# A change to a kernel

A Trainium2 kernel in Tile for eight cores. Each change is traced through the code before it is run; then its result is given, and at the end why.

## The inputs

From the reference program:

~~~python
D_MODEL = 1024
BATCH = 1
SEQ = 128
DEPTH = 2
DEC_BATCH = 1
DEC_SEQ = 256
PAST_LEN = 128
GRID_W = 64
N_HEADS = 8
QK_NOPE = 64
QK_ROPE = 32
V_HEAD = 64
Q_LORA = 384
KV_LORA = 256
AXIS_ROPE = QK_ROPE // 2
ROPE_THETA = 10000.0
Q_BLOCK = 128
W_CONF = D_MODEL // 4
CONF_K = 31
W_SC = D_MODEL // 4
SC_K = 3
W_FN = D_MODEL // 4
FN_GROUPS = 4
FN_GROUP_W = W_FN // FN_GROUPS
N_BRANCH = 4
FF_HIDDEN = ((8 * D_MODEL // 3 + 255) // 256) * 256
EPS = 1e-6
OFF_QA = 0
OFF_KVA = OFF_QA + Q_LORA
OFF_CONF = OFF_KVA + KV_LORA + QK_ROPE
OFF_SC = OFF_CONF + 2 * W_CONF
OFF_FN = OFF_SC + 3 * W_SC
OFF_GATE = OFF_FN + W_FN
IN_COLS = OFF_GATE + N_BRANCH * D_MODEL
kernel_name = 'hybrid_mla_conv_fourier_diffusion_step'
_drawn_inputs = setup_float32
def setup_float32(seed: int = 0) -> dict:
    key = jax.random.key(0)
    ks = iter(jax.random.split(key, 40))
    def nrm(shape, scale):
        return jax.random.normal(next(ks), shape, jnp.float32) * scale
    def gain(shape):
        return 1.0 + nrm(shape, 0.02)
    d = D_MODEL
    return {
        'x_prompt': nrm((BATCH, SEQ, d), 1.0),
        'x_sample': nrm((DEC_BATCH, DEC_SEQ, d), 1.0),
        'cache_ckv': nrm((DEC_BATCH, DEPTH, PAST_LEN, KV_LORA), 1.0),
        'cache_krope': nrm((DEC_BATCH, DEPTH, PAST_LEN, QK_ROPE), 1.0),
        'c': nrm((DEC_BATCH, d), 1.0),
        'c_ctx': nrm((d,), 1.0),
        'w_ada': nrm((DEPTH, d, 6 * d), 0.5 * d ** -0.5),
        'b_ada': nrm((DEPTH, 6 * d), 0.01),
        'g_norm1': gain((DEPTH, d)),
        'g_norm2': gain((DEPTH, d)),
        'w_in': nrm((DEPTH, d, IN_COLS), d ** -0.5),
        'g_qa': gain((DEPTH, Q_LORA)),
        'w_qb': nrm((DEPTH, Q_LORA, N_HEADS * (QK_NOPE + QK_ROPE)), Q_LORA ** -0.5),
        'g_kva': gain((DEPTH, KV_LORA)),
        'w_kvb': nrm((DEPTH, KV_LORA, N_HEADS * (QK_NOPE + V_HEAD)), KV_LORA ** -0.5),
        'w_o_mla': nrm((DEPTH, N_HEADS * V_HEAD, d), (N_HEADS * V_HEAD) ** -0.5),
        'w_conf_dw': nrm((DEPTH, CONF_K, W_CONF), CONF_K ** -0.5),
        'b_conf_dw': nrm((DEPTH, W_CONF), 0.01),
        'g_conf_ln': gain((DEPTH, W_CONF)),
        'b_conf_ln': nrm((DEPTH, W_CONF), 0.01),
        'w_conf_pw': nrm((DEPTH, W_CONF, d), W_CONF ** -0.5),
        'w_sc_conv': nrm((DEPTH, SC_K, W_SC), SC_K ** -0.5),
        'w_sc_out': nrm((DEPTH, W_SC, d), W_SC ** -0.5),
        'w_fn': nrm((DEPTH, W_FN, d), W_FN ** -0.5),
        'w_out': nrm((DEPTH, d, d), d ** -0.5),
        'w_ffn_gate': nrm((DEPTH, d, FF_HIDDEN), d ** -0.5),
        'w_ffn_up': nrm((DEPTH, d, FF_HIDDEN), d ** -0.5),
        'w_ffn_down': nrm((DEPTH, FF_HIDDEN, d), FF_HIDDEN ** -0.5),
        'g_final': gain((d,)),
    }
def setup_float32(seed=0):
    import zlib
    import numpy as np
    out = dict(_drawn_inputs(seed))
    spreads = {}
    factors = {'cache_ckv': 5.12,
     'cache_krope': 8.0,
     'b_ada': 3.076,
     'g_norm1': 2.845,
     'g_norm2': 6.742,
     'g_qa': 8.0,
     'g_kva': 7.691,
     'b_conf_dw': 23.988,
     'g_conf_ln': 53.297,
     'b_conf_ln': 182.823,
     'g_final': 20.052}
    for name, (base, spread) in spreads.items():
        noise = np.random.default_rng([zlib.crc32(name.encode()), seed]).standard_normal(out[name].shape)
        drawn = base * np.exp(spread * noise) if base else spread * noise
        out[name] = __import__('jax').numpy.asarray(drawn.astype(out[name].dtype))
    for name, factor in factors.items():
        out[name] = (out[name] * factor).astype(out[name].dtype)
    return out
def setup_inputs():
    return {k: jnp.asarray(v).astype(jnp.bfloat16) for k, v in setup_float32(0).items()}
~~~

## The kernel

This version passes the check below. Parts that the changes do not touch are left out, as marked.

~~~python
import numpy as np
import ml_dtypes
import concourse.bass as bass
import concourse.tile as tile
from concourse import mybir
BF = mybir.dt.bfloat16
F32 = mybir.dt.float32
ALU = mybir.AluOpType
ACTF = mybir.ActivationFunctionType
AX = mybir.AxisListType
GROUPS = [list(range(8))]
EPS = 1e-6
ALL8 = ("core_a", "core_b", "hbm")
STREAMS = ("P", "S")
NTOK = {"P": 128, "S": 256}
COND = {"P": 0, "S": 1}
def input_shard_spec():
    return {
        "x_prompt": (None, ALL8, None),
        "x_sample": (None, ALL8, None),
        "c": (None, ALL8),
        "c_ctx": (ALL8,),
        "w_ada": (None, ALL8, None),
        "w_qb": (None, None, ALL8),
        "w_kvb": (None, None, ALL8),
        "w_o_mla": (None, None, ALL8),
        "w_conf_dw": (None, None, ALL8),
        "b_conf_dw": (None, ALL8),
        "w_conf_pw": (None, None, ALL8),
        "w_sc_conv": (None, None, ALL8),
        "w_sc_out": (None, None, ALL8),
        "w_fn": (None, None, ALL8),
        "w_ffn_gate": (None, None, ALL8),
        "w_ffn_up": (None, None, ALL8),
        "w_ffn_down": (None, ALL8, None),
    }
def _consts():
# ... lines 38 to 41 left out
    def add(name, arr):
        nonlocal off
        full = np.zeros((128, arr.shape[1]), np.float64)
        full[: arr.shape[0]] = arr
        cols[name] = (off, arr.shape[1])
        off += arr.shape[1]
        parts.append(full)
    add("ident", np.eye(128))
# ... lines 50 to 55 left out
    add("ident4", np.tile(np.eye(32), (4, 1)))
    for name, L in (("S", 256), ("P", 128)):
        k = np.arange(L)
        ang = 2 * np.pi * np.outer(k, k) / L
        for nm, m in (("c", np.cos(ang)), ("s", -np.sin(ang))):
            m = m / np.sqrt(L)
            m = m.reshape(L // 128, 128, L).transpose(1, 0, 2).reshape(128, -1)
            add("dft_" + nm + name, m)
    cb = np.concatenate(parts, 1).astype(bf)
    k = np.arange(64)
    ang = 2 * np.pi * np.outer(k, k) / 64
# ... lines 67 to 71 left out
    col_pos = np.tile(np.arange(64), rows).astype(np.float64)
    inv = 10000.0 ** (-np.arange(0, 16, 2) / 16.0)
    cosT = np.zeros((32, n))
    sinT = np.zeros((32, n))
    for a, pos in enumerate((row_pos, col_pos)):
        ang = pos[None, :] * inv[:, None]
        for hlf in range(2):
            r = slice(16 * a + 8 * hlf, 16 * a + 8 * hlf + 8)
            cosT[r] = np.cos(ang)
            sinT[r] = (-np.sin(ang)) if hlf == 0 else np.sin(ang)
    rope = np.ones((128, 2 * n))
    rope[64:96, :n] = cosT
    rope[96:128, :n] = sinT
    rope[0:32, n:] = cosT
    rope[32:64, n:] = sinT
    return cb, cols, f64, rope.astype(np.float32)
def kernel(tc, ins, outs):
    nc = tc.nc
    cb_np, ccols, f64_np, rope_np = _consts()
    cb_d = nc.inline_tensor(cb_np, name="cst_bf")
    f64_d = nc.inline_tensor(f64_np, name="cst_f64")
    rope_d = nc.inline_tensor(rope_np, name="cst_rope")
    pid = nc.sync.partition_id()
    with (
        tc.sbuf_pool(name="w", bufs=1) as wp,
        tc.sbuf_pool(name="act", bufs=1) as ap_,
        tc.sbuf_pool(name="tmp", bufs=1) as tp,
        tc.psum_pool(name="ps", bufs=8) as pp,
    ):
        pe, act, dve, pool, sp = nc.tensor, nc.scalar, nc.vector, nc.gpsimd, nc.sync
        def psum(dt=F32, name="ps"):
            return pp.tile([128, 512 if dt == F32 else 1024], dt, name=name, tag="ps")
        def mm(out, pairs):
            n = len(pairs)
            for i, (a, b) in enumerate(pairs):
                pe.matmul(out, a, b, start=(i == 0), stop=(i == n - 1))
        def xchg(stream, dst, src, **pat):
            with tc.collective(replica_groups=GROUPS, shared_outs=[dst], sems=1, stream=stream) as cc:
                (recv,) = cc.sems
                inc = cc.remote_dma_broadcast_einops(dst, src, remote_sem=recv, **pat)
                cc.wait_inc(recv, inc, acquire=[dst])
        x_tok = ap_.tile([48, 1024], BF, name="x_tok")
        sp.dma_start(out=x_tok[0:16, :], in_=ins["x_prompt"][0])
        sp.dma_start(out=x_tok[16:48, :], in_=ins["x_sample"][0])
        ccol = ap_.tile([128, 2], BF, name="ccol")
        act.dma_start(out=ccol[:, 0:1], in_=ins["c_ctx"].rearrange("(p o) -> p o", o=1))
        act.dma_start(out=ccol[:, 1:2], in_=ins["c"].rearrange("o p -> p o"))
        wada = {}
        wada[0, 0] = wp.tile([128, 2048], BF, name="wada0a", tag="wa")
        wada[0, 1] = wp.tile([128, 4096], BF, name="wada0b", tag="wb")
        wada[1, 0] = wp.tile([128, 2048], BF, name="wada1a", tag="wa")
        wada[1, 1] = wp.tile([128, 4096], BF, name="wada1b", tag="wb")
        sp.dma_start(out=wada[0, 0][:], in_=ins["w_ada"][0][:, 0:2048])
        cb = wp.tile([128, cb_np.shape[1]], BF, name="cb")
        nid = 128
        act.dma_start(out=cb[:, 0:nid], in_=cb_d[:, 0:nid])
        v1 = ap_.tile([96, 128], BF, name="v1")
        act.dma_start(out=v1[:], in_=ins["b_ada"].rearrange("l (q p) -> (l q) p", p=128))
        def C(name, rows=128):
            o, w = ccols[name]
            return cb[0:rows, o : o + w]
        ident = C("ident")
        W3 = {}
        Wg = {}
        for l in range(2):
            W3[l] = [wp.tile([128, 8, 128], BF, name=f"w3_{l}_{t}") for t in range(3)]
            Wg[l] = wp.tile([128, 8, 4, 128], BF, name=f"wg_{l}")
        def load_w3(l):
            w = ins["w_in"][l].rearrange("(k p) c -> p k c", p=128)
            A, B, Cc = W3[l]
            segs = [
                (A, 0, 48, 0 + pid * 48),
                (A, 48, 32, 384 + pid * 32),
                (A, 96, 32, 1184 + 256 + pid * 32),
                (Cc, 0, 32, 640),
                (B, 64, 32, 672 + pid * 32),
                (Cc, 64, 32, 672 + 256 + pid * 32),
                (B, 96, 32, 1184 + 512 + pid * 32),
                (Cc, 96, 32, 1184 + pid * 32),
                (B, 0, 64, 1952 + (pid // 2) * 64),
            ]
            pool.memset(A[:, :, 80:96], 0.0)
            for t, c0, wd, src in segs:
                sp.dma_start(out=t[:, :, c0 : c0 + wd], in_=w[:, :, bass.ds(src, wd)])
            s4 = Cc[:, :, 0:32].rearrange("p k (a h e) -> p k a h e", a=2, h=2)
            d4 = Cc[:, :, 32:64].rearrange("p k (a h e) -> p k a h e", a=2, h=2)
            for hh in range(2):
                pool.tensor_copy(d4[:, :, :, hh, :], s4[:, :, :, 1 - hh, :])
        def load_wg(l):
            w = ins["w_in"][l].rearrange("(k p) c -> p k c", p=128)
            for i in range(4):
                sp.dma_start(out=Wg[l][:, :, i, :], in_=w[:, :, bass.ds(2208 + 1024 * i + pid * 128, 128)])
        load_w3(0)
        v2 = ap_.tile([82, 128], BF, name="v2")
        dve.memset(v2[:], 0.0)
        q = act
        q.dma_start(out=v2[0:16, :], in_=ins["g_norm1"].rearrange("l (k p) -> (l k) p", p=128))
        q.dma_start(out=v2[16:32, :], in_=ins["g_norm2"].rearrange("l (k p) -> (l k) p", p=128))
        q = pool
        q.dma_start(out=v2[32:40, :], in_=ins["g_final"].rearrange("(k p) -> k p", p=128))
        for l in range(2):
            q.dma_start(
                out=v2[40 + 3 * l : 43 + 3 * l, :].rearrange("j (r p) -> j r p", p=16),
                in_=ins["g_qa"][l].rearrange("(r j p) -> j r p", j=3, p=16),
            )
            for base, nm in ((46, "g_kva"), (50, "g_conf_ln"), (54, "b_conf_ln")):
                q.dma_start(
                    out=v2[base + 2 * l : base + 2 * l + 2, :].rearrange("j (r p) -> j r p", p=16),
                    in_=ins[nm][l].rearrange("(r j p) -> j r p", j=2, p=16),
                )
            q.dma_start(
                out=v2[58 + 8 * l : 65 + 8 * l, :].rearrange("j (s c) -> j s c", s=4),
                in_=ins["w_conf_dw"][l][0:28, :].rearrange("(j s) c -> j s c", s=4),
            )
            q.dma_start(
                out=v2[65 + 8 * l : 66 + 8 * l, 0:96].rearrange("j (s c) -> j s c", s=3),
                in_=ins["w_conf_dw"][l][28:31, :].unsqueeze(0),
            )
        q.dma_start(out=v2[74:80, 96:128], in_=ins["w_sc_conv"].rearrange("l k c -> (l k) c"))
        q.dma_start(out=v2[80:82, 0:32], in_=ins["b_conf_dw"][:, :])
        ncb = cb_np.shape[1]
        act.dma_start(out=cb[:, nid:ncb], in_=cb_d[:, nid:ncb])
        rope = wp.tile([128, 512], F32, name="rope")
        act.dma_start(out=rope[:], in_=rope_d[:, :])
        ropeq = rope[:, 0:256]
        ropek = rope[0:64, 256:512]
        f64 = wp.tile([64, 64], BF, name="f64")
        Wq, Wkv, Wkvg, Wo, Wpw, Wsc, Wfn, Wout, Wfg, Wfu, Wfd = ({} for _ in range(11))
        cck, ckr, gkb = {}, {}, {}
        for l in range(2):
            Wq[l] = wp.tile([128, 3, 128], BF, name=f"wq{l}")
            Wkv[l] = wp.tile([128, 2, 128], BF, name=f"wkv{l}")
            Wkvg[l] = wp.tile([128, 2, 128], BF, name=f"wkvg{l}")
            Wo[l] = wp.tile([128, 4, 128], BF, name=f"wo{l}")
            Wpw[l] = wp.tile([128, 2, 128], BF, name=f"wpw{l}")
            Wsc[l] = wp.tile([128, 2, 128], BF, name=f"wsc{l}")
            Wfn[l] = wp.tile([128, 2, 128], BF, name=f"wfn{l}")
            cck[l] = ap_.tile([128, 256], BF, name=f"cck{l}")
            ckr[l] = ap_.tile([128, 64], BF, name=f"ckr{l}")
            gkb[l] = ap_.tile([128, 256], BF, name=f"gkb{l}")
        def load_jp(dst, src, j, ncol, q):
            sv = src.rearrange("(r j p) c -> j r p c", j=j, p=16)
            for jj in range(j):
                q.dma_start(out=dst[:, jj, 0:ncol], in_=sv[jj])
        def load_attn(l):
            load_jp(Wq[l], ins["w_qb"][l], 3, 96, sp)
            load_jp(Wkv[l], ins["w_kvb"][l], 2, 128, sp)
            sp.dma_start(out=cck[l][:], in_=ins["cache_ckv"][0, l])
            sp.dma_start(out=ckr[l][:, 0:32], in_=ins["cache_krope"][0, l])
            sp.dma_start(out=gkb[l][:], in_=ins["g_kva"][l].partition_broadcast(128))
        def load_br(l):
            load_jp(Wpw[l], ins["w_conf_pw"][l], 2, 128, sp)
            load_jp(Wsc[l], ins["w_sc_out"][l], 2, 128, sp)
            load_jp(Wfn[l], ins["w_fn"][l], 2, 128, sp)
            load_jp(Wo[l], ins["w_o_mla"][l], 4, 128, sp)
        def load_out(l):
            sp.dma_start(out=Wout[l][:], in_=ins["w_out"][l].rearrange("(k p) c -> p k c", p=128))
        def load_ffn(l):
            Wfd[l] = wp.tile([128, 3, 1024], BF, name=f"wfd{l}", tag="wfd")
            Wfu[l] = wp.tile([128, 8, 352], BF, name=f"wfu{l}", tag="wfu")
            Wfg[l] = wp.tile([128, 8, 352], BF, name=f"wfg{l}", tag="wfg")
            sp.dma_start(out=Wfg[l][:], in_=ins["w_ffn_gate"][l].rearrange("(k p) c -> p k c", p=128))
            sp.dma_start(out=Wfu[l][:], in_=ins["w_ffn_up"][l].rearrange("(k p) c -> p k c", p=128))
            sp.dma_start(
                out=Wfd[l][:, 0:2, :], in_=ins["w_ffn_down"][l][0:256, :].rearrange("(k p) c -> p k c", p=128)
            )
            sp.dma_start(out=Wfd[l][0:96, 2, :], in_=ins["w_ffn_down"][l][256:352, :])
        Wout[0] = wp.tile([128, 8, 1024], BF, name="wout0", tag="wout")
        load_attn(0)
        sp.dma_start(out=f64[:], in_=f64_d[:, bass.ds((pid % 2) * 64, 64)])
        load_wg(0)
        sp.dma_start(out=wada[0, 1][:], in_=ins["w_ada"][0][:, 2048:6144])
        load_br(0)
        load_out(0)
        load_ffn(0)
        load_w3(1)
        load_attn(1)
        load_wg(1)
        load_br(1)
        sp.dma_start(out=wada[1, 0][:], in_=ins["w_ada"][1][:, 0:2048])
        sp.dma_start(out=wada[1, 1][:], in_=ins["w_ada"][1][:, 2048:6144])
        ones_col = ap_.tile([128, 4], BF, name="ones_col")
        dve.memset(ones_col[:, 0:1], 1.0 / 1024)
        dve.memset(ones_col[:, 1:2], 0.25)
        dve.memset(ones_col[:, 2:4], 1.0 / 256)
        cneg = ap_.tile([128, 128], BF, name="cneg")
        dve.memset(cneg[:], -1.0 / 256)
        ones_bf = ap_.tile([128, 128], BF, name="ones_bf")
        dve.memset(ones_bf[:], 1.0)
        ones_f = ap_.tile([128, 128], F32, name="ones_f")
        dve.memset(ones_f[:], 1.0)
        mhalf = ap_.tile([128, 4], F32, name="mhalf")
        dve.memset(mhalf[:], -0.5)
        epsq = ap_.tile([128, 4], F32, name="epsq")
        dve.memset(epsq[:], EPS)
        dve.memset(epsq[:].rearrange("p (t o) -> p t o", o=2)[:, :, 0], 96 * EPS)
        ident_f = ap_.tile([32, 32], F32, name="ident_f")
# ... lines 269 to 272 left out
        for k in range(8):
            pe.transpose(pxv[:, k, :], x_tok[0:48, 128 * k : 128 * k + 128], ident[0:48, 0:48])
        for s, o in (("P", 0), ("S", 16)):
            nt = NTOK[s] // 8
            xs[s] = ap_.tile([128, 8, nt], F32, name=f"x0{s}")
            dve.tensor_copy(xs[s][:], pxv[:, :, o : o + nt])
        cth = ap_.tile([128, 2], F32, name="cth")
        act.activation(cth[:], ccol[:], ACTF.Tanh, scale=0.5)
        csil2 = ap_.tile([128, 2], F32, name="csil2")
        dve.scalar_tensor_tensor(csil2[:], cth[:], 1.0, ccol[:], ALU.add, ALU.mult)
        csil = ap_.tile([128, 2], BF, name="csil")
        dve.tensor_scalar(csil[:], csil2[:], 0.5, None, ALU.mult)
        pv = psum(BF)
        pe.transpose(pv[:, 0:96], v1[:], ident[0:96, 0:96])
        badaT = ap_.tile([128, 96], F32, name="badaT")
        dve.tensor_copy(badaT[:], pv[:, 0:96])
        pv2 = psum(BF)
        pe.transpose(pv2[:, 0:82], v2[:], ident[0:82, 0:82])
        vT = ap_.tile([128, 82], F32, name="vT")
        dve.tensor_copy(vT[:], pv2[:, 0:82])
        mod = [ap_.tile([128, 48, 2], F32, name=f"mod{l}") for l in range(2)]
        def mods(l, q0, q1, tag):
            nq = q1 - q0
            pm = psum()
            for i in range(nq):
                wt, c0 = (wada[l, 0], 128 * (q0 + i)) if q0 + i < 16 else (wada[l, 1], 128 * (q0 + i - 16))
                pe.matmul(pm[:, 2 * i : 2 * i + 2], wt[:, c0 : c0 + 128], csil[:], start=True, stop=True)
            msrc = ap_.tile([128, 2 * nq], F32, name=f"msrc{tag}")
            dve.tensor_copy(msrc[:], pm[:, 0 : 2 * nq])
            mdst_ = ap_.tile([128, 768], F32, name=f"mdst{tag}", tag="mdst")
            mdst = mdst_[:, 0 : 16 * nq].rearrange("p (r f) -> p r f", r=8)
            xchg("M", mdst, msrc[:], repeat="R p f -> S p R f")
            red = ap_.tile([128, 2 * nq], F32, name=f"mred{tag}")
            dve.tensor_reduce(red[:], mdst.rearrange("p r f -> p f r"), AX.X, ALU.add)
            dve.tensor_tensor(
                mod[l][:, q0:q1, :],
                red[:].rearrange("p (q o) -> p q o", o=2),
                badaT[:, 48 * l + q0 : 48 * l + q1].unsqueeze(2).to_broadcast([128, nq, 2]),
                ALU.add,
            )
        def gmul(l, which):
            gm = ap_.tile([128, 8, 2], F32, name=f"gm{which}_{l}")
            sc = 8 if which == 1 else 32
            gcol = vT[:, (0 if which == 1 else 16) + 8 * l : (0 if which == 1 else 16) + 8 * l + 8]
            dve.scalar_tensor_tensor(
                gm[:], mod[l][:, sc : sc + 8, :], 1.0, gcol.unsqueeze(2).to_broadcast([128, 8, 2]), ALU.add, ALU.mult
            )
            return gm
        def ghalf(l, which):
            g = ap_.tile([128, 8, 2], F32, name=f"gh{which}_{l}")
            o = 16 if which == 1 else 40
            dve.tensor_scalar(g[:], mod[l][:, o : o + 8, :], 0.5, None, ALU.mult)
            return g
        GM1, GM2, GH1, GH2 = {}, {}, {}, {}
        mods(0, 0, 16, "0a")
        GM1[0] = gmul(0, 1)
        CW, SCW = {}, {}
        U4, SB = {}, {}
        kctx, vctx = {}, {}
        def prep(l):
            w8 = ap_.tile([128, 8], F32, name=f"w8_{l}")
            dve.tensor_scalar(w8[:], vT[:, 58 + 8 * l : 66 + 8 * l], 0.5, None, ALU.mult)
            CW[l] = wp.tile([128, 8, 32], BF, name=f"cw{l}")
            pool.tensor_tensor(
                CW[l][:],
                C("ident4").unsqueeze(1).to_broadcast([128, 8, 32]),
                w8[:].unsqueeze(2).to_broadcast([128, 8, 32]),
                ALU.mult,
            )
            SCW[l] = wp.tile([128, 3, 32], BF, name=f"scw{l}")
            pool.tensor_tensor(
                SCW[l][96:128],
                C("ident4")[96:128].unsqueeze(1).to_broadcast([32, 3, 32]),
                vT[96:128, 74 + 3 * l : 77 + 3 * l].unsqueeze(2).to_broadcast([32, 3, 32]),
                ALU.mult,
            )
            s4 = Wq[l][:, :, 64:96].rearrange("p k (a h e) -> p k a h e", a=2, h=2)
            d4 = Wq[l][:, :, 96:128].rearrange("p k (a h e) -> p k a h e", a=2, h=2)
            for hh in range(2):
                pool.tensor_copy(d4[:, :, :, hh, :], s4[:, :, :, 1 - hh, :])
            for j in range(3):
                col = 40 + 3 * l + j
                pool.tensor_scalar(Wq[l][:, j, :], Wq[l][:, j, :], vT[:, col : col + 1], None, ALU.mult)
            for h in range(2):
                col = 46 + 2 * l + h
                pool.tensor_scalar(Wkvg[l][:, h, :], Wkv[l][:, h, :], vT[:, col : col + 1], None, ALU.mult)
            kx = ap_.tile([128, 384], BF, name=f"kxS{l}")
            vx = ap_.tile([128, 3, 64], BF, name=f"vxS{l}")
            kctx[l], vctx[l] = kx, vx
            ccp = tp.tile([128, 2, 128], BF, name="ccp", bufs=2)
            pool.tensor_copy(
                ccp[:].rearrange("t h (r p) -> t h r p", p=16),
                cck[l][:].rearrange("t (r h p) -> t h r p", h=2, p=16),
            )
            pt = psum(BF)
            for h in range(2):
                pe.transpose(pt[:, 128 * h : 128 * h + 128], ccp[:, h, :], ident)
            cT = tp.tile([128, 2, 128], BF, name="cT")
            act.copy(cT[:].rearrange("p h t -> p (h t)"), pt[:, 0:256])
            pk = psum()
            mm(pk[0:64, 0:128], [(Wkv[l][:, h, 0:64], cT[:, h, :]) for h in range(2)])
            mm(pk[:, 128:192], [(cT[:, h, :], Wkv[l][:, h, 64:128]) for h in range(2)])
            act.copy(kx[0:64, 0:128], pk[0:64, 0:128])
            act.copy(vx[:, 0, :], pk[:, 128:192])
            pool.tensor_copy(ckr[l][:, 32:64], ckr[l][:, 0:32])
            pr = psum(BF)
            pe.transpose(pr[64:128, 0:128], ckr[l][:], ident)
            act.copy(kx[64:128, 0:128], pr[64:128, 0:128])
            for s in STREAMS:
                n = NTOK[s]
                U4[s, l] = ap_.tile([128, n + 32], BF, name=f"u4{s}{l}", tag=f"u4{s}{l}", bufs=1)
                pool.memset(U4[s, l][:], 0.0)
                SB[s, l] = ap_.tile([128, n + 2], BF, name=f"sb{s}{l}")
                pool.memset(SB[s, l][96:128, :], 0.0)
        def rms_scale(s, x, tag):
            nt = NTOK[s] // 8
            sq = tp.tile([128, 8, nt], BF, name=f"sq{s}")
# ... lines 390 to 392 left out
            vv = tp.tile([32, 2], F32, name=f"vv{s}")
            dve.tensor_scalar(vv[0:nt, 0:1], p1[0:nt, 0:1], EPS, None, ALU.add)
            pool.tensor_tensor(vv[0:nt, 1:2], vv[0:nt, 0:1], mhalf[0:nt, 0:1], ALU.pow)
            dg = tp.tile([32, 32], F32, name=f"dg{s}", bufs=2)
            dve.tensor_scalar(dg[0:nt, 0:nt], ident_f[0:nt, 0:nt], vv[0:nt, 1:2], None, ALU.mult)
            p2 = psum()
            pe.matmul(p2[:, 0:nt], ones_f[0:nt, :], dg[0:nt, 0:nt], start=True, stop=True)
            return p2[:, 0:nt].unsqueeze(1).to_broadcast([128, 8, nt])
        def norm_mod_send(s, x, gm, mod_l, sh_q, tag):
            nt = NTOK[s] // 8
            c = COND[s]
            R = rms_scale(s, x, tag)
            xm = tp.tile([128, 8, nt], F32, name=f"xm{s}", bufs=2)
            dve.tensor_tensor(xm[:], x[:], gm[:, :, c].unsqueeze(2).to_broadcast([128, 8, nt]), ALU.mult)
            xr = tp.tile([128, 8, nt], F32, name=f"xr{s}", bufs=2)
            dve.tensor_tensor(xr[:], xm[:], R, ALU.mult)
            hs = tp.tile([128, 8, nt], BF, name=f"hs{s}")
            dve.tensor_tensor(
                hs[:], xr[:], mod_l[:, sh_q : sh_q + 8, c].unsqueeze(2).to_broadcast([128, 8, nt]), ALU.add
            )
            hd = ap_.tile([128, 8, 8 * nt], BF, name=f"hd{s}{tag}", tag=f"hd{s}", bufs=2)
            xchg(s, hd[:], hs[:].rearrange("p k t -> p (k t)"), repeat="R p f -> S p R f")
            return hd[:].rearrange("p r (k t) -> p r k t", t=nt)
        ST = {}
        def stage_in(s, l, h):
# ... lines 418 to 421 left out
            qam = tp.tile([80, n], BF, name=f"qam{s}")
            act.copy(qam[:], pa[0:80, 0:n])
            qd = ap_.tile([128, 5, n], BF, name=f"qd{s}{l}", tag=f"qd{s}", bufs=1)
# ... lines 425 to 430 left out
            if s == "S":
                km = tp.tile([64, n], BF, name="km")
                dve.tensor_tensor(km[:], pc[0:64, 0:n], ropek, ALU.mult)
                ST[s, l, "km"] = km
            else:
                kx = ap_.tile([128, 128], BF, name=f"kxP{l}")
                act.copy(kx[64:96, :], pc[0:32, 0:n])
                ST[s, l, "kx"] = kx
            thg = tp.tile([128, n], F32, name=f"thg{s}")
# ... lines 440 to 442 left out
            for sh in (0, 1, 3):
                pool.tensor_copy(u4[32 * sh : 32 * sh + 32, 15 - sh : 15 - sh + n], u4[64:96, 13 : 13 + n])
            xss = tp.tile([128, n], F32, name=f"xss{s}")
            act.copy(xss[96:128, :], pb[96:128, 0:n])
            sb = SB[s, l]
            dve.tensor_tensor(sb[96:128, 1 : 1 + n], pa[96:128, 0:n], xss[96:128, :], ALU.mult)
            gbs = tp.tile([128, n], F32, name=f"gbs{s}")
            act.copy(gbs[32:64, :], pc[96:128, 0:n])
            uT = tp.tile([64, n], BF, name=f"uT{s}")
# ... lines 452 to 456 left out
            f1 = tp.tile([128, ntt, 64], BF, name=f"f1{s}")
            dve.tensor_copy(f1[:].rearrange("p t c -> p (t c)"), pf[:, 0 : 64 * ntt])
            msg = tp.tile([96, n], BF, name=f"bmsg{s}")
# ... lines 460 to 463 left out
            pdf = psum()
            dc, ds = C("dft_c" + s), C("dft_s" + s)
            prs = []
            for t in range(ntt):
                prs.append((f1[:, t, 0:32], dc[:, t * n : t * n + n]))
                prs.append((f1[:, t, 32:64], ds[:, t * n : t * n + n]))
            mm(pdf[64:96, 0:n], prs)
            act.activation(msg[0:32, :], pcv[0:32, 0:n], ACTF.Identity, bias=vT[0:32, 80 + l : 81 + l])
            dve.tensor_tensor(msg[32:64, :], psc[32:64, 0:n], gbs[32:64, :], ALU.mult)
            act.copy(msg[64:96, :], pdf[64:96, 0:n])
            bd = ap_.tile([128, 6, n], BF, name=f"bd{s}{l}", tag=f"bd{s}", bufs=1)
            xchg(s, bd[:], msg[:], repeat="R (j p) f -> S (R p) j f", sizes={"p": 16, "j": 6})
            ST[s, l, "bd"] = bd
        def stage_gates(s, l, h):
            n = NTOK[s]
            th = tp.tile([128, 4, n], BF, name=f"gth{s}")
            for i in range(4):
                pg = psum()
                mm(pg[:, 0:n], [(Wg[l][:, k, i, :], h[:, :, k, :]) for k in range(8)])
                act.activation(th[:, i, :], pg[:, 0:n], ACTF.Tanh, scale=0.5)
            ST[s, l, "th"] = th
        def stage_attn(s, l):
# ... lines 486 to 488 left out
            sqd = tp.tile([128, 5, n], BF, name=f"sqd{s}")
# ... lines 490 to 496 left out
            st = tp.tile([128, 4], F32, name=f"st{s}")
            dve.tensor_tensor(st[:, 0 : 2 * ntt], pst[:, 0 : 2 * ntt], epsq[:, 0 : 2 * ntt], ALU.add)
            rr = tp.tile([128, 4], F32, name=f"rr{s}")
            pool.tensor_tensor(rr[:, 0 : 2 * ntt], st[:, 0 : 2 * ntt], mhalf[:, 0 : 2 * ntt], ALU.pow)
            pq = psum()
            mm(pq[:, 0:n], [(Wq[l][:, j, :], qd[:, j, :]) for j in range(3)])
            qx = tp.tile([128, n], BF, name=f"qx{s}")
            if s == "S":
# ... lines 505 to 507 left out
            else:
# ... lines 509 to 511 left out
                vx = tp.tile([128, 1, 64], BF, name="vxP")
            nk = koff + n
            kn = tp.tile([128, ntt, 64], BF, name=f"kn{s}")
            for t in range(ntt):
                ts = slice(128 * t, 128 * t + 128)
                pkv = psum()
                mm(pkv[:, 0:128], [(qd[:, 3 + h, ts], Wkvg[l][:, h, :]) for h in range(2)])
                rv = rr[:, 2 * t + 1 : 2 * t + 2]
                dve.tensor_scalar(kn[:, t, :], pkv[:, 0:64], rv, None, ALU.mult)
                act.activation(vx[:, v0 + t, :], pkv[:, 64:128], ACTF.Copy, scale=rv)
            pkt = psum(BF)
# ... lines 523 to 532 left out
            for t in range(ntt):
# ... lines 534 to 537 left out
                sm = tp.tile([128, 4], F32, name=f"sm{s}", bufs=2)
                dve.tensor_reduce(sm[:, 0:1], psx[:, 0:nk], AX.X, ALU.max)
                dve.scalar_tensor_tensor(sm[:, 1:2], sm[:, 0:1], -1.0, rq, ALU.mult, ALU.mult)
                pr = tp.tile([128, nk], BF, name=f"pr{s}", bufs=2)
                act.activation(pr[:], psx[:, 0:nk], ACTF.Exp, bias=sm[:, 1:2], scale=rq, accum_out=sm[:, 2:3])
                dve.reciprocal(sm[:, 3:4], sm[:, 2:3])
                pn = tp.tile([128, nk], BF, name=f"pn{s}", bufs=2)
                dve.tensor_scalar(pn[:], pr[:], sm[:, 3:4], None, ALU.mult)
                for ch in range(nch):
                    pe.transpose(pptv[:, ch, ts], pn[:, 128 * ch : 128 * ch + 128], ident)
            pT = tp.tile([128, nch, n], BF, name=f"pT{s}")
            for ch in range(nch):
                if ch % 2 == 0:
                    dve.tensor_copy(pT[:, ch, :], pptv[:, ch, :])
                else:
                    act.copy(pT[:, ch, :], pptv[:, ch, :])
            po = psum()
            mm(po[0:64, 0:n], [(vx[:, ch, :], pT[:, ch, :]) for ch in range(nch)])
            osb = tp.tile([64, n], BF, name=f"osb{s}")
            act.copy(osb[:], po[0:64, 0:n])
            od = ap_.tile([128, 4, n], BF, name=f"od{s}{l}", tag=f"od{s}", bufs=1)
# ... lines 559 to 562 left out
        def stage_cache_out(l):
# ... lines 564 to 568 left out
            co = ap_.tile([128, 256], BF, name=f"co{l}")
            for h in range(2):
                dve.scalar_tensor_tensor(
                    co[:].rearrange("t (r h p) -> t h r p", h=2, p=16)[:, h],
                    pc2[:, 128 * h : 128 * h + 128].rearrange("t (r p) -> t r p", p=16),
                    rr[:, 1:2],
                    gkb[l][:].rearrange("t (r h p) -> t h r p", h=2, p=16)[:, h],
                    ALU.mult,
                    ALU.mult,
                )
            ko = ap_.tile([128, 32], BF, name=f"ko{l}")
            act.copy(ko[:], pc2[:, 256:288])
            sp.dma_start(out=outs[2][0, l], in_=co[:])
            sp.dma_start(out=outs[3][0, l], in_=ko[:])
        def stage_branches(s, l):
            n = NTOK[s]
            ntt = n // 128
            bd, th = ST[s, l, "bd"], ST[s, l, "th"]
            d = tp.tile([128, 2, n], BF, name=f"lnd{s}")
            dsq = tp.tile([128, 2, n], BF, name=f"lnq{s}")
            for h in range(2):
                pd = psum()
                mm(pd[:, 0:n], [(C("cdiag") if hh == h else cneg[:], bd[:, hh, :]) for hh in range(2)])
                dve.tensor_copy(d[:, h, :], pd[:, 0:n])
                act.activation(dsq[:, h, :], pd[:, 0:n], ACTF.Square)
# ... lines 594 to 597 left out
            lv = tp.tile([128, 4], F32, name=f"lv{s}")
            dve.tensor_scalar(lv[:, 0:ntt], pst[:, 0:ntt], EPS, None, ALU.add)
            pool.tensor_tensor(lv[:, 2 : 2 + ntt], lv[:, 0:ntt], mhalf[:, 0:ntt], ALU.pow)
            pR = psum()
            for t in range(ntt):
                dg = tp.tile([128, 128], BF, name=f"ldg{s}", bufs=2)
                dve.tensor_scalar(dg[:], ident, lv[:, 2 + t : 3 + t], None, ALU.mult)
                pe.matmul(pR[:, 128 * t : 128 * t + 128], ones_bf[:], dg[:], start=True, stop=True)
            un = tp.tile([128, 2, n], BF, name=f"un{s}")
            for h in range(2):
                dn = tp.tile([128, n], F32, name=f"dn{s}", bufs=2)
                dve.tensor_tensor(dn[:], d[:, h, :], pR[:, 0:n], ALU.mult)
                zz = tp.tile([128, n], F32, name=f"zz{s}", bufs=2)
# ... lines 611 to 613 left out
                tz = tp.tile([128, n], BF, name=f"tz{s}", bufs=2)
                act.activation(tz[:], zz[:], ACTF.Tanh)
                dve.scalar_tensor_tensor(un[:, h, :], tz[:], 1.0, zz[:], ALU.add, ALU.mult)
            m = tp.tile([128, n], BF, name=f"m{s}")
            rhs = {1: (Wpw[l], un[:]), 2: (Wsc[l], bd[:, 2:4, :]), 3: (Wfn[l], bd[:, 4:6, :])}
            t2 = tp.tile([128, 2, n], BF, name=f"mt{s}")
# ... lines 620 to 625 left out
            m2 = tp.tile([128, n], BF, name=f"m2{s}")
            pool.tensor_tensor(m2[:], t2[:, 0, :], t2[:, 1, :], ALU.add)
            m3 = tp.tile([128, n], F32, name=f"m3{s}")
            dve.tensor_tensor(m3[:], m[:], m2[:], ALU.add)
            ST[s, l, "m"] = m3
        def stage_merge(s, l):
# ... lines 632 to 636 left out
            ma = tp.tile([128, n], F32, name=f"ma{s}")
            dve.scalar_tensor_tensor(ma[:], th[:, 0, :], 1.0, py[:, 0:n], ALU.add, ALU.mult)
            mg = tp.tile([128, n], BF, name=f"mg{s}")
            dve.tensor_tensor(mg[:], ma[:], ST[s, l, "m"][:], ALU.add)
            md = ap_.tile([128, 8, nt], BF, name=f"md{s}{l}", tag=f"md{s}", bufs=1)
            xchg(s, md[:], mg[:].rearrange("p (s t) -> p s t", t=nt), rearrange="R p S t -> S p R t")
            return md
        def stage_out(s, l, md):
            nt = NTOK[s] // 8
            c = COND[s]
            po = psum()
            pov = po[:, 0 : 8 * nt].rearrange("p (k t) -> p k t", t=nt)
            for ko in range(8):
                mm(pov[:, ko, :], [(Wout[l][:, r, 128 * ko : 128 * ko + 128], md[:, r, :]) for r in range(8)])
            t = tp.tile([128, 8, nt], F32, name=f"xt{s}")
            dve.tensor_tensor(t[:], pov, GH1[l][:, :, c].unsqueeze(2).to_broadcast([128, 8, nt]), ALU.mult)
            x1 = ap_.tile([128, 8, nt], F32, name=f"x1{s}{l}", tag=f"x1{s}", bufs=1)
            dve.tensor_tensor(x1[:], t[:], xs[s][:], ALU.add)
            return x1
        def stage_ffn(s, l, h):
            n = NTOK[s]
            nt = n // 8
            hid = tp.tile([128, 3, n], BF, name=f"hid{s}")
            for i, w in enumerate((128, 128, 96)):
                cs = slice(128 * i, 128 * i + w)
                pg, pu = psum(), psum()
                mm(pg[0:w, 0:n], [(Wfg[l][:, k, cs], h[:, :, k, :]) for k in range(8)])
                mm(pu[0:w, 0:n], [(Wfu[l][:, k, cs], h[:, :, k, :]) for k in range(8)])
                tg = tp.tile([128, n], BF, name=f"tg{s}", bufs=2)
                act.activation(tg[0:w, :], pg[0:w, 0:n], ACTF.Tanh, scale=0.5)
                sg = tp.tile([128, n], F32, name=f"sg{s}", bufs=2)
                dve.scalar_tensor_tensor(sg[0:w, :], tg[0:w, :], 1.0, pg[0:w, 0:n], ALU.add, ALU.mult)
                dve.tensor_tensor(hid[0:w, i, :], sg[0:w, :], pu[0:w, 0:n], ALU.mult)
            pd_ = tp.tile([128, 8, 8 * nt], BF, name=f"pd{s}")
            pdv = pd_[:].rearrange("p s (k t) -> p s k t", t=nt)
            for ko in range(8):
                pdn = psum()
                cs = slice(128 * ko, 128 * ko + 128)
                mm(
                    pdn[:, 0:n],
                    [(Wfd[l][0:w, i, cs], hid[0:w, i, :]) for i, w in enumerate((128, 128, 96))],
                )
                pv_ = pdn[:, 0:n].rearrange("p (s t) -> p s t", t=nt)
                if ko % 2 == 0:
                    act.copy(pdv[:, :, ko, :], pv_)
                else:
                    dve.tensor_copy(pdv[:, :, ko, :], pv_)
            ed = ap_.tile([128, 8, 8 * nt], BF, name=f"ed{s}{l}", tag=f"hd{s}", bufs=2)
            xchg(s, ed[:], pd_[:], rearrange="R p S f -> S p R f")
            return ed
        def stage_res(s, l, ed, x1):
# ... lines 688 to 691 left out
            t = tp.tile([128, 8, nt], F32, name=f"xt{s}")
            dve.tensor_tensor(
                t[:],
                ps_[:, 0 : 8 * nt].rearrange("p (k t) -> p k t", t=nt),
                GH2[l][:, :, c].unsqueeze(2).to_broadcast([128, 8, nt]),
                ALU.mult,
            )
            x2 = ap_.tile([128, 8, nt], F32, name=f"x2{s}{l}", tag=f"x2{s}", bufs=1)
            dve.tensor_tensor(x2[:], t[:], x1[:], ALU.add)
            return x2
        def stage_final(s, x):
            nt = NTOK[s] // 8
            R = rms_scale(s, x, "f")
            xm = tp.tile([128, 8, nt], F32, name=f"xm{s}", bufs=2)
            dve.tensor_tensor(xm[:], x[:], vT[:, 32:40].unsqueeze(2).to_broadcast([128, 8, nt]), ALU.mult)
            yb = tp.tile([128, 8, nt], BF, name=f"yb{s}")
            dve.tensor_tensor(yb[:], xm[:], R, ALU.mult)
# ... lines 709 to 711 left out
            yt = tp.tile([32, 1024], BF, name=f"yt{s}")
# ... lines 713 to 715 left out
            yd = ap_.tile([128, j, 1024], BF, name=f"yd{s}", tag=f"hd{s}", bufs=2)
# ... lines 717 to 721 left out
        lnh = ap_.tile([128, 8], F32, name="lnh")
# ... lines 723 to 729 left out
        for l in range(2):
# ... lines 731 to 750 left out
            if l == 0:
                Wout[1] = wp.tile([128, 8, 1024], BF, name="wout1", tag="wout")
# ... lines 753 to 765 left out
~~~

## The check

Each version is built for the chip and then run in the instruction-level simulator with its race detector on. The run must end, and the outputs must be finite and agree with the reference within bounds. A version can fail by a data race, a semaphore race, a deadlock, NaN or inf, wrong values, a read of memory that it has not written, or a refusal by the build. The simulator fills memory that was never written with NaN and refuses most reads of bytes that still belong to an earlier tile. Tile gives a tile its slot at its first write; tiles of one tag take their slots in the order in which the code first writes them, while other ready work may be reordered; a deadlock over slots is found when the kernel is built.

## Change 1, to the kernel above

~~~diff
--- before.py
+++ after.py
@@ -110,9 +110,6 @@
                 (recv,) = cc.sems
                 inc = cc.remote_dma_broadcast_einops(dst, src, remote_sem=recv, **pat)
                 cc.wait_inc(recv, inc, acquire=[dst])
-        x_tok = ap_.tile([48, 1024], BF, name="x_tok")
-        sp.dma_start(out=x_tok[0:16, :], in_=ins["x_prompt"][0])
-        sp.dma_start(out=x_tok[16:48, :], in_=ins["x_sample"][0])
         ccol = ap_.tile([128, 2], BF, name="ccol")
         act.dma_start(out=ccol[:, 0:1], in_=ins["c_ctx"].rearrange("(p o) -> p o", o=1))
         act.dma_start(out=ccol[:, 1:2], in_=ins["c"].rearrange("o p -> p o"))
@@ -121,7 +118,17 @@
         wada[0, 1] = wp.tile([128, 4096], BF, name="wada0b", tag="wb")
         wada[1, 0] = wp.tile([128, 2048], BF, name="wada1a", tag="wa")
         wada[1, 1] = wp.tile([128, 4096], BF, name="wada1b", tag="wb")
-        sp.dma_start(out=wada[0, 0][:], in_=ins["w_ada"][0][:, 0:2048])
+        def load_ada(l, half):
+            w0 = 2048 * half
+            step = 512 if half == 0 else 1024
+            for c0 in range(0, 2048 + 2048 * half, step):
+                sp.dma_start(
+                    out=wada[l, half][:, c0 : c0 + step], in_=ins["w_ada"][l][:, w0 + c0 : w0 + c0 + step]
+                )
+        load_ada(0, 0)
+        x_tok = ap_.tile([48, 1024], BF, name="x_tok")
+        sp.dma_start(out=x_tok[0:16, :], in_=ins["x_prompt"][0])
+        sp.dma_start(out=x_tok[16:48, :], in_=ins["x_sample"][0])
         cb = wp.tile([128, cb_np.shape[1]], BF, name="cb")
         nid = 128
         act.dma_start(out=cb[:, 0:nid], in_=cb_d[:, 0:nid])
@@ -160,39 +167,39 @@
         def load_wg(l):
             w = ins["w_in"][l].rearrange("(k p) c -> p k c", p=128)
             for i in range(4):
-                sp.dma_start(out=Wg[l][:, :, i, :], in_=w[:, :, bass.ds(2208 + 1024 * i + pid * 128, 128)])
+                for k in (0, 4):
+                    sp.dma_start(
+                        out=Wg[l][:, k : k + 4, i, :],
+                        in_=w[:, k : k + 4, bass.ds(2208 + 1024 * i + pid * 128, 128)],
+                    )
         load_w3(0)
         v2 = ap_.tile([82, 128], BF, name="v2")
         dve.memset(v2[:], 0.0)
-        q = act
-        q.dma_start(out=v2[0:16, :], in_=ins["g_norm1"].rearrange("l (k p) -> (l k) p", p=128))
-        q.dma_start(out=v2[16:32, :], in_=ins["g_norm2"].rearrange("l (k p) -> (l k) p", p=128))
-        q = pool
-        q.dma_start(out=v2[32:40, :], in_=ins["g_final"].rearrange("(k p) -> k p", p=128))
+        act.dma_start(out=v2[0:16, :], in_=ins["g_norm1"].rearrange("l (k p) -> (l k) p", p=128))
+        act.dma_start(out=v2[16:32, :], in_=ins["g_norm2"].rearrange("l (k p) -> (l k) p", p=128))
+        act.dma_start(out=v2[32:40, :], in_=ins["g_final"].rearrange("(k p) -> k p", p=128))
+        act.dma_start(
+            out=v2[58:72, :].rearrange("(l j) (s c) -> l j s c", l=2, s=4),
+            in_=ins["w_conf_dw"][:, 0:28, :].rearrange("l (j s) c -> l j s c", s=4),
+        )
+        act.dma_start(
+            out=v2[72:74, 0:96].rearrange("l (s c) -> l s c", s=3),
+            in_=ins["w_conf_dw"][:, 28:31, :],
+        )
+        act.dma_start(out=v2[74:80, 96:128], in_=ins["w_sc_conv"].rearrange("l k c -> (l k) c"))
+        act.dma_start(out=v2[80:82, 0:32], in_=ins["b_conf_dw"][:, :])
         for l in range(2):
-            q.dma_start(
+            act.dma_start(
                 out=v2[40 + 3 * l : 43 + 3 * l, :].rearrange("j (r p) -> j r p", p=16),
                 in_=ins["g_qa"][l].rearrange("(r j p) -> j r p", j=3, p=16),
             )
             for base, nm in ((46, "g_kva"), (50, "g_conf_ln"), (54, "b_conf_ln")):
-                q.dma_start(
+                act.dma_start(
                     out=v2[base + 2 * l : base + 2 * l + 2, :].rearrange("j (r p) -> j r p", p=16),
                     in_=ins[nm][l].rearrange("(r j p) -> j r p", j=2, p=16),
                 )
-            q.dma_start(
-                out=v2[58 + 8 * l : 65 + 8 * l, :].rearrange("j (s c) -> j s c", s=4),
-                in_=ins["w_conf_dw"][l][0:28, :].rearrange("(j s) c -> j s c", s=4),
-            )
-            q.dma_start(
-                out=v2[65 + 8 * l : 66 + 8 * l, 0:96].rearrange("j (s c) -> j s c", s=3),
-                in_=ins["w_conf_dw"][l][28:31, :].unsqueeze(0),
-            )
-        q.dma_start(out=v2[74:80, 96:128], in_=ins["w_sc_conv"].rearrange("l k c -> (l k) c"))
-        q.dma_start(out=v2[80:82, 0:32], in_=ins["b_conf_dw"][:, :])
         ncb = cb_np.shape[1]
-        act.dma_start(out=cb[:, nid:ncb], in_=cb_d[:, nid:ncb])
         rope = wp.tile([128, 512], F32, name="rope")
-        act.dma_start(out=rope[:], in_=rope_d[:, :])
         ropeq = rope[:, 0:256]
         ropek = rope[0:64, 256:512]
         f64 = wp.tile([64, 64], BF, name="f64")
@@ -213,43 +220,49 @@
             sv = src.rearrange("(r j p) c -> j r p c", j=j, p=16)
             for jj in range(j):
                 q.dma_start(out=dst[:, jj, 0:ncol], in_=sv[jj])
-        def load_attn(l):
-            load_jp(Wq[l], ins["w_qb"][l], 3, 96, sp)
-            load_jp(Wkv[l], ins["w_kvb"][l], 2, 128, sp)
-            sp.dma_start(out=cck[l][:], in_=ins["cache_ckv"][0, l])
-            sp.dma_start(out=ckr[l][:, 0:32], in_=ins["cache_krope"][0, l])
-            sp.dma_start(out=gkb[l][:], in_=ins["g_kva"][l].partition_broadcast(128))
+        def load_attn(l, q):
+            load_jp(Wq[l], ins["w_qb"][l], 3, 96, q)
+            load_jp(Wkv[l], ins["w_kvb"][l], 2, 128, q)
+            q.dma_start(out=cck[l][:], in_=ins["cache_ckv"][0, l])
+            q.dma_start(out=ckr[l][:, 0:32], in_=ins["cache_krope"][0, l])
+            q.dma_start(out=gkb[l][:], in_=ins["g_kva"][l].partition_broadcast(128))
         def load_br(l):
             load_jp(Wpw[l], ins["w_conf_pw"][l], 2, 128, sp)
             load_jp(Wsc[l], ins["w_sc_out"][l], 2, 128, sp)
             load_jp(Wfn[l], ins["w_fn"][l], 2, 128, sp)
             load_jp(Wo[l], ins["w_o_mla"][l], 4, 128, sp)
         def load_out(l):
-            sp.dma_start(out=Wout[l][:], in_=ins["w_out"][l].rearrange("(k p) c -> p k c", p=128))
+            w = ins["w_out"][l].rearrange("(k p) c -> p k c", p=128)
+            for k in range(8):
+                sp.dma_start(out=Wout[l][:, k, :], in_=w[:, k, :])
         def load_ffn(l):
+            Wfg[l] = wp.tile([128, 8, 352], BF, name=f"wfg{l}", tag="wfg")
+            Wfu[l] = wp.tile([128, 8, 352], BF, name=f"wfu{l}", tag="wfu")
             Wfd[l] = wp.tile([128, 3, 1024], BF, name=f"wfd{l}", tag="wfd")
-            Wfu[l] = wp.tile([128, 8, 352], BF, name=f"wfu{l}", tag="wfu")
-            Wfg[l] = wp.tile([128, 8, 352], BF, name=f"wfg{l}", tag="wfg")
-            sp.dma_start(out=Wfg[l][:], in_=ins["w_ffn_gate"][l].rearrange("(k p) c -> p k c", p=128))
-            sp.dma_start(out=Wfu[l][:], in_=ins["w_ffn_up"][l].rearrange("(k p) c -> p k c", p=128))
-            sp.dma_start(
-                out=Wfd[l][:, 0:2, :], in_=ins["w_ffn_down"][l][0:256, :].rearrange("(k p) c -> p k c", p=128)
-            )
-            sp.dma_start(out=Wfd[l][0:96, 2, :], in_=ins["w_ffn_down"][l][256:352, :])
+            for t, nm in ((Wfg, "w_ffn_gate"), (Wfu, "w_ffn_up")):
+                w = ins[nm][l].rearrange("(k p) c -> p k c", p=128)
+                for k in range(0, 8, 2):
+                    sp.dma_start(out=t[l][:, k : k + 2, :], in_=w[:, k : k + 2, :])
+            for i, wd in enumerate((128, 128, 96)):
+                sp.dma_start(out=Wfd[l][0:wd, i, :], in_=ins["w_ffn_down"][l][128 * i : 128 * i + wd, :])
         Wout[0] = wp.tile([128, 8, 1024], BF, name="wout0", tag="wout")
-        load_attn(0)
+        load_attn(0, pool)
         sp.dma_start(out=f64[:], in_=f64_d[:, bass.ds((pid % 2) * 64, 64)])
+        for c0 in range(nid, cb_np.shape[1], 512):
+            c1 = min(c0 + 512, cb_np.shape[1])
+            sp.dma_start(out=cb[:, c0:c1], in_=cb_d[:, c0:c1])
+        sp.dma_start(out=rope[:], in_=rope_d[:, :])
         load_wg(0)
-        sp.dma_start(out=wada[0, 1][:], in_=ins["w_ada"][0][:, 2048:6144])
+        load_ada(0, 1)
         load_br(0)
         load_out(0)
         load_ffn(0)
         load_w3(1)
-        load_attn(1)
+        load_attn(1, sp)
         load_wg(1)
         load_br(1)
-        sp.dma_start(out=wada[1, 0][:], in_=ins["w_ada"][1][:, 0:2048])
-        sp.dma_start(out=wada[1, 1][:], in_=ins["w_ada"][1][:, 2048:6144])
+        load_ada(1, 0)
+        load_ada(1, 1)
         ones_col = ap_.tile([128, 4], BF, name="ones_col")
         dve.memset(ones_col[:, 0:1], 1.0 / 1024)
         dve.memset(ones_col[:, 1:2], 0.25)
@@ -331,16 +344,17 @@
         kctx, vctx = {}, {}
         def prep(l):
             w8 = ap_.tile([128, 8], F32, name=f"w8_{l}")
-            dve.tensor_scalar(w8[:], vT[:, 58 + 8 * l : 66 + 8 * l], 0.5, None, ALU.mult)
+            dve.tensor_scalar(w8[:, 0:7], vT[:, 58 + 7 * l : 65 + 7 * l], 0.5, None, ALU.mult)
+            dve.tensor_scalar(w8[:, 7:8], vT[:, 72 + l : 73 + l], 0.5, None, ALU.mult)
             CW[l] = wp.tile([128, 8, 32], BF, name=f"cw{l}")
-            pool.tensor_tensor(
+            dve.tensor_tensor(
                 CW[l][:],
                 C("ident4").unsqueeze(1).to_broadcast([128, 8, 32]),
                 w8[:].unsqueeze(2).to_broadcast([128, 8, 32]),
                 ALU.mult,
             )
             SCW[l] = wp.tile([128, 3, 32], BF, name=f"scw{l}")
-            pool.tensor_tensor(
+            dve.tensor_tensor(
                 SCW[l][96:128],
                 C("ident4")[96:128].unsqueeze(1).to_broadcast([32, 3, 32]),
                 vT[96:128, 74 + 3 * l : 77 + 3 * l].unsqueeze(2).to_broadcast([32, 3, 32]),
@@ -349,13 +363,13 @@
             s4 = Wq[l][:, :, 64:96].rearrange("p k (a h e) -> p k a h e", a=2, h=2)
             d4 = Wq[l][:, :, 96:128].rearrange("p k (a h e) -> p k a h e", a=2, h=2)
             for hh in range(2):
-                pool.tensor_copy(d4[:, :, :, hh, :], s4[:, :, :, 1 - hh, :])
+                dve.tensor_copy(d4[:, :, :, hh, :], s4[:, :, :, 1 - hh, :])
             for j in range(3):
                 col = 40 + 3 * l + j
-                pool.tensor_scalar(Wq[l][:, j, :], Wq[l][:, j, :], vT[:, col : col + 1], None, ALU.mult)
+                dve.tensor_scalar(Wq[l][:, j, :], Wq[l][:, j, :], vT[:, col : col + 1], None, ALU.mult)
             for h in range(2):
                 col = 46 + 2 * l + h
-                pool.tensor_scalar(Wkvg[l][:, h, :], Wkv[l][:, h, :], vT[:, col : col + 1], None, ALU.mult)
+                dve.tensor_scalar(Wkvg[l][:, h, :], Wkv[l][:, h, :], vT[:, col : col + 1], None, ALU.mult)
             kx = ap_.tile([128, 384], BF, name=f"kxS{l}")
             vx = ap_.tile([128, 3, 64], BF, name=f"vxS{l}")
             kctx[l], vctx[l] = kx, vx
~~~

### Trace

1. The hunks in diff order.
 - `x_tok` and its two loads move below the first ada load, on the same queue. No shape changes.
 - The `wada` load becomes `load_ada(l, half)`, four column pieces. Tags "wa" and "wb" are unchanged.
 - `load_wg`: each gate's load splits into k halves 0:4 and 4:8.
 - `v2`: all loads go on `act`. The conv rows for both layers are packed at rows 58:72 and 72:74. The bulk `cb` and `rope` loads leave `act`.
 - `load_attn` takes a queue: `pool` for layer 0, `sp` for layer 1.
 - `load_out`: 8 pieces. `load_ffn`: the tile() calls are reordered; pieces of two k for gate and up, three pieces for down.
 - Driver lines: `cb` in 512-column pieces and `rope` go on `sp` after `f64`; `load_ada` replaces the whole loads.
 - `prep`: `w8` is filled by two writes. The products for CW, SCW, Wq and Wkvg, and the Wq swap copy, move from `pool` to `dve`.

2. `load_ada` ranges. For half 0, w0=0, step=512 and the range ends at 2048: c0=0, 512, 1024, 1536, covering columns 0:2048 of a 2048-wide tile. For half 1, w0=2048, step=1024 and the range ends at 4096: c0=0, 1024, 2048, 3072, so the last piece writes 3072:4096 from source 5120:6144. The source width is 6*1024=6144. Every byte `mods` reads through `c0 : c0 + 128` is written: i=15 reads 1920:2048, and q=47 reads 128*31=3968:4096.

3. Could the shared slots "wa"/"wb" now cycle? First writes of "wa": `load_ada(0, 0)` early, then `load_ada(1, 0)` after `load_br(1)`. "wb": `load_ada(0, 1)`, then `load_ada(1, 1)`. The first tile of each tag is written first, as before, and the second still needs the release of the first by its `mods` readers. Those readers need `csil`, the layer-0 ada loads and PSUM. `ccol` comes on `act`, and its loads wait for nothing from the second tile. The new `sp` loads (`cb` pieces, `rope`) stand before `load_ada(1, 0)` in code, so nothing the `mods` calls need has been put behind the load that waits for them. The edge is one way.

4. Is `x_tok` still written before use? Its reader is `pe.transpose(pxv[:, k, :], x_tok[0:48, ...`, far below. Rows 0:16 and 16:48 are both written, and the name is bound before the reader. Tile makes the transpose wait on both transfers.

5. `load_wg`: with k=0 the destination is `Wg[l][:, 0:4, i, :]`, shape [128,4,128], and the source is `w[:, 0:4, ds(...,128)]`, the same shape. With k=4 it is 4:8. i=3 reads from 2208+3072+pid*128; for pid=7 the end is 5280+896+128=6304. IN_COLS: 384+288=672, +512=1184, +768=1952, +256=2208, +4096=6304. In bounds. `pid` comes from `nc.sync`, and every load using it is still on `sp`, `f64` included; the loads moved to `pool` and `act` carry no `pid`.

6. `v2` row map. The scale uses `vT[:, 58 + 7 * l : 65 + 7 * l]` and `vT[:, 72 + l : 73 + l]`. For l=0 these are rows 58:65 and row 72; for l=1, rows 65:72 and row 73. The load puts (l, j) at 58+7l+j, so l=1, j=6 lands at 71. The tail rows 72 and 73 get taps 28:31 in columns 0:96. Columns 96:128 stay zero from `dve.memset(v2[:], 0.0)`, so the absent 32nd tap has weight 0. Rows 74:80 and 80:82 keep their places, as do 40:46 and 46:58. No printed line still uses 8*l with base 58; the convolution lines in stage_in are left out, but they have `CW[l]`, whose layout is unchanged: w8 column j still holds taps 4j..4j+3.

7. Is the SBUF view `v2[58:72, :].rearrange("(l j) (s c) -> l j s c", l=2, s=4)` legal? As written its dims are l: 7 rows x 2, j: 1 row x 7, s: 32 x 4, c: 1 x 32. The Trainium skill, on DMA rules for kernel authors, warns that an SBUF-side pattern whose non-leading dim steps whole partitions builds and runs but lands in the wrong bytes, since the partition comes from dim 0 alone. Read literally, j is such a dim: data would land in partitions 58 and 65 only, and rows 59..64 and 66..71 would stay zero.
 Against that, l and j on this side are exactly collapsible: 2 steps of 7 rows over 7 steps of 1 row are 14 consecutive rows, and s, c form one run of 128. The region equals `v2[58:72, :]` in plain order, so a builder that folds adjacent dims emits rows x 14, elements x 128. Only the source keeps l apart (layer stride 31*32=992 elements against 28*32=896).
 Do the two sides need equal dims? `q.dma_start(out=dst[:, jj, 0:ncol], in_=sv[jj])` pairs a [128, ncol] destination with an [8,16,ncol] source whose r and p do not merge. So a destination of plain rows beside a split source is a form this builder already accepts. Whether folding happens here is not printed. This is the one open item; the flat meaning of the view is the intended one.

8. `v2[72:74, 0:96].rearrange("l (s c) -> l s c", s=3)` has partitions in dim 0 and [2,3,32] against source [2,3,32]. Legal. The `act` loads write disjoint parts of `v2` after the memset, and the `pv2` transpose reads 0:82 after all of them.

9. `load_attn(0, pool)`: plain bf16 copies, 3 for Wq, 2 for Wkv, then `cck`, `ckr`, `gkb`. GpSimd may issue plain copies and a source may repeat, so `partition_broadcast(128)` is allowed. `prep` reads of `Wq[0]`, `Wkv[0]` and `cck[0]` are tile dependencies whichever queue issues. GpSimd descriptor writing can be held while VectorE has the shared port, which delays and does not lose it.

10. `cb` pieces: the first covers 0:128 on `act`; the loop starts at nid=128 and ends with c1=min(...), so the columns are covered without gap or overlap. The `cb_d` dtype is BF on both sides; `rope` is F32 on both. A `C(...)` span may cross a piece boundary, and its reader then depends on both writers.

11. `load_out`: k=0..7 writes `Wout[l][:, k, :]`, [128,1024] each. `Wout[1]` is created inside the final loop, as before; its call there is left out. `load_ffn`: pieces k=0,2,4,6 cover 8 k; the down pieces are rows 0:128, 128:256 and 256:352 with wd=96. Partitions 96:128 of the last slab stay unwritten, and the matmul reads `Wfd[l][0:w, i, cs]` with w=96, so they are never read. The tags "wfg", "wfu" and "wfd" are separate, so the new tile() order shares no slot. Written before read: yes.

12. `prep` on VectorE. CW: inputs `ident4` bf16 from partition 0 and `w8` F32 from partition 0, output SBUF bf16. SCW: `C("ident4")[96:128]` and `vT[96:128...]` both start in quadrant 3, so the different-quadrant hang does not arise. The in-place `Wq` scaling has identical input and output patterns and an fp32 [128,1] scalar. `d4[:, :, :, hh, :]` is 128 x 3 x 2 x 8, its columns 96:128 disjoint from the source's 64:96, and both hh writes precede the scaling. No PSUM operand, and no reduction for a low-precision check to refuse.

13. The moved ops turn GpSimd-to-TensorE edges into VectorE-to-TensorE edges, which Tile orders. The remaining `pool` op between them, the `ccp` copy, reads only `cck`. No tile was added or enlarged.

14. Weighing: nothing printed gives a race, cycle or unwritten read. The riskiest new access is the split-partition view of rows 58:72. It closes if the four dims are taken as the 14 adjacent rows they denote, which the loader of step 7 makes plausible; otherwise the convolution taps come out wrong and finite. No other place competes with it. The forecast is a pass, with wrong values as the main alternative.

Verdict before the run: it passes the check (chance of passing: 69 in 100).

### Result

The version read memory that it had not written, or went out of bounds.

~~~text
concourse.bass_interp.WorkerFailure: Worker process crashed during simulation: 1 (exit code 1), 2 (exit code 1), 4 (exit code 1), 6 (exit code 1), 7 (exit code 1), 8 (exit code 1)
Worker 1 raised ValueError: v2_146: access pattern [[896, 2], [1, 896]] at element offset 7424, with 2-byte elements, spans bytes [0, 1792) of each partition, counted from the tensor's first byte there, but the tensor's bytes there are [0, 256). On trn2 a run past the end does not wrap into the next partition: it lands on whatever is allocated after the tensor in the same one. Keep the access inside the tensor, or allocate one tensor that covers the whole range
(The other workers' errors are in this exception's `raised`, and on stderr.)
~~~

## Trying a fix

Step 7 named this fault: offset 7424 is row 58 times 128 columns, and `[[896, 2], [1, 896]]` is `l` stepping seven rows with `j s c` folded into one run: 1792 bytes against 256 per partition. The destination needs single-row steps in dim 0.

~~~diff
--- before.py
+++ after.py
@@ -179,8 +179,9 @@
         act.dma_start(out=v2[16:32, :], in_=ins["g_norm2"].rearrange("l (k p) -> (l k) p", p=128))
         act.dma_start(out=v2[32:40, :], in_=ins["g_final"].rearrange("(k p) -> k p", p=128))
-        act.dma_start(
-            out=v2[58:72, :].rearrange("(l j) (s c) -> l j s c", l=2, s=4),
-            in_=ins["w_conf_dw"][:, 0:28, :].rearrange("l (j s) c -> l j s c", s=4),
-        )
+        for l in range(2):
+            act.dma_start(
+                out=v2[58 + 7 * l : 65 + 7 * l, :].rearrange("j (s c) -> j s c", s=4),
+                in_=ins["w_conf_dw"][l][0:28, :].rearrange("(j s) c -> j s c", s=4),
+            )
         act.dma_start(
             out=v2[72:74, 0:96].rearrange("l (s c) -> l s c", s=3),
~~~

Each layer's destination now has seven partitions in dim 0, one row apart, and 128 elements in each: the form the passing kernel used. Rows 58:65 and 65:72 match what `prep` reads. The view of rows 72:74 already steps one row. One DMA is added on `act`, and no space. The remaining risk is a fault elsewhere in this wide change that the crash hid; the traced ranges and dependencies give no sign of one, so a pass is expected. Chance of passing: 88 in 100.

The patched version passed the check.

The run confirms that the patched version passes the whole check; it was not run on a chip. The patch cures the fault: each layer's rows stand in dim 0, and no order is added beyond one more load on `act`. It gives up the merging of the layers for these seven-row loads alone. The merged load of rows 72:74 stays, with its partitions in dim 0, and needs no mending.

## Why change 1 failed

The rule that decides the case is the one step 7 took from the Trainium skill's page on DMA: an SBUF access takes its partition from dim 0 only, and later dims run on inside that partition. Before the change, the loop over `l` with `"j (s c) -> j s c"` protected these lines, since it kept the row dim `j` leading.

A chip would be harmed by the skill's account: the extra bytes land on whatever follows `v2` in those partitions, and the other rows keep the memset's zeros (not run).

The trace in hindsight. Step 7 reached the place, quoted the rule and predicted data in partitions 58 and 65 only. It then excused the line because `l` and `j` are "exactly collapsible" to 14 rows, although it granted that no printed text shows the folding. The source's layer stride is 992 against 28*32 = 896, so the source keeps `l` apart while its 896 elements per layer form one run. The printed pattern has that same shape, with `l` left in front.

The comparison with `load_jp` did not help. Its destination `dst[:, jj, 0:ncol]` has the partitions in dim 0 alone, while only the DRAM side is split; the new view splits the SBUF partitions themselves.

Step 6 had already stated as fact that the load puts (l, j) at 58+7l+j, which is only the intended placement. Step 7's warning counted rows left at zero, and the last step expected finite wrong taps; neither counted the overrun past the row of `v2`.

Step 13 has a slip that does not bear on the failure: the `ccp` copy is not the only `pool` op left in `prep`, since the `ckr` copy, which feeds a transpose, and the `U4` and `SB` memsets stay there too.

To carry over. When a change merges per-layer DMA loads into one, check that the SBUF side still has all its partitions in dim 0; a rearrange that puts another dim in front of the row dim can turn the rows into a run past the tensor's row, as here, where whole rows folded into one run.
